# A change to a kernel

A Trainium2 kernel in raw Bass. Each change is traced through the code before it is run; then its result is given, and at the end why.

## The inputs

From the reference program:

~~~python
D_MODEL = 1024
BATCH = 1
SEQ = 256
DEPTH = 1
HEAD_DIM = 64
SB_HEADS = 4
DSA_HEADS = 4
NSA_HEADS = 4
BRANCH_WIDTH = 4 * HEAD_DIM
IDX_HEADS = 4
IDX_DIM = 64
DSA_TOPK = 256
CMP_LEN = 32
CMP_STRIDE = 16
CMP_HIDDEN = 128
SEL_LEN = 64
SEL_TOPN = 16
WINDOW = 512
N_MEM = 256
MEM_HEADS = 4
MEM_HEAD_DIM = 64
D_FF = ((8 * D_MODEL + 3 * 256 - 1) // (3 * 256)) * 256
Q_BLOCK = 128
ROPE_THETA = 10000.0
RMS_EPS = 1e-6
FORCED_SCORE = 1e4
IN_SPLITS = (
    ('q_a', SB_HEADS * HEAD_DIM), ('k_a', SB_HEADS * HEAD_DIM), ('v_a', SB_HEADS * HEAD_DIM),
    ('q_b', DSA_HEADS * HEAD_DIM), ('k_b', HEAD_DIM), ('v_b', HEAD_DIM),
    ('q_idx', IDX_HEADS * IDX_DIM), ('k_idx', IDX_DIM), ('w_idx', IDX_HEADS),
    ('q_c', NSA_HEADS * HEAD_DIM), ('k_cmp', HEAD_DIM), ('v_cmp', HEAD_DIM),
    ('k_sel', HEAD_DIM), ('v_sel', HEAD_DIM), ('k_win', HEAD_DIM), ('v_win', HEAD_DIM),
    ('g_c', NSA_HEADS * 3),
    ('g_merge', 3 * D_MODEL),
)
FOX_HEADS = 8
def setup_inputs(seed=0):
    out = dict(first_inputs(seed))
    for name, value in second_inputs(seed + 1).items():
        if name != "x":
            out[name + "_2"] = value
    return out
def setup_inputs(seed=0):
    import zlib
    import numpy as np
    out = dict(_drawn_inputs(seed))
    spreads = {}
    factors = {'cmp_pos_k': 8.0,
     'cmp_pos_v': 3.814,
     'norm_mem_q': 8.0,
     'norm_mem_kv': 6.516,
     'q_norm_gain_2': 8.0,
     'k_norm_gain_2': 8.0,
     'fox_out_gain_2': 8.0,
     'ret_out_gain_2': 8.0}
    for name, (base, spread) in spreads.items():
        noise = np.random.default_rng([zlib.crc32(name.encode()), seed]).standard_normal(out[name].shape)
        drawn = base * np.exp(spread * noise) if base else spread * noise
        out[name] = __import__('jax').numpy.asarray(drawn.astype(out[name].dtype))
    for name, factor in factors.items():
        out[name] = (out[name] * factor).astype(out[name].dtype)
    return out
~~~

## The kernel

This version passes the check below. Parts that the changes do not touch are left out, as marked.

~~~python
from contextlib import ExitStack
import numpy as np
import concourse.bass as bass
from concourse import mybir
F32 = mybir.dt.float32
F32R = mybir.dt.float32r
ALU = mybir.AluOpType
ACT = mybir.ActivationFunctionType
X = mybir.AxisListType.X
P = 128
T = 256
NT = T // P
D = 1024
KD = D // P
HD = 64
SCALE = HD ** -0.5
EPS = 1e-6
# ... lines 18 to 21 left out
CMP_LEN, CMP_STRIDE, CMP_HIDDEN = 32, 16, 128
NC = (T - CMP_LEN) // CMP_STRIDE + 1
# ... lines 24 to 28 left out
FH, RH, RD = 8, 4, 128
AUG = HD + 2
QA, KA, VA, QB, KB, VB, QI, KI, WI, QC, KCMP, VCMP, KSEL, VSEL, KWIN, VWIN, GC, GM = np.cumsum(
# ... lines 32 to 34 left out
FQ, FK, FV, FOG, FF, RQ, RK, RV, RG = np.cumsum([0, 512, 512, 512, 512, 8, 512, 512, 512]).tolist()
# ... lines 36 to 41 left out
COL_AT = dict(norm_mix=0, norm_mem_kv=8, norm_mem_q=16, norm_ffn=24, b_ada=32, pos_k=80, pos_v=96,
# ... lines 43 to 57 left out
    for n, hd in (("1", HD), ("2", RD)):
# ... lines 59 to 71 left out
GAIN = {0: "norm_mix", 1: "norm_mem_kv", 2: "norm_mem_q", 3: "norm_ffn"}
def plan():
# ... lines 74 to 84 left out
    where = {b: s for s, b in enumerate(blocks)}
    table, raw, split_to = [], [], [0]
    def add(*step):
        table.append(step)
    def split(upto):
        while split_to[0] <= min(upto, len(blocks) - 1):
            s = split_to[0]
            add("round", s)
            add("residue", s)
            raw.append(("split", s))
            split_to[0] += 1
# ... lines 96 to 101 left out
    def block(*b, evac_now=True, ahead=True, hidden_first=False, between=None):
        s = where[b]
        split(s)
        if between:
            add("block", s, 0)
            steps(between)
            add("block", s, 1)
        else:
            add("block", s)
        if hidden and hidden_first:
            add("hidden", hidden.pop(0))
        if ahead:
            split(s + 2)
        if hidden and not hidden_first:
            add("hidden", hidden.pop(0))
        if evac_now and b[0] not in ("up", "out", "mem_o", "ffn_out", "out2", "mlp_out"):
            evac(s)
    def steps(some):
        for step in some:
            if step[0] == "split":
                split(where[step[1:]])
            else:
                if step[0] == "cmp_product" and step[2] == 0:
                    raw.append(("cmp_w1", step[1]))
                add(*step)
                if step[0] == "pv" and step[1] in UNIT_ENDS:
                    add("o_group", UNIT_ENDS[step[1]])
# ... lines 129 to 191 left out
    steps([("suffix", 0), ("rope1", 0)])
    block("proj", 7, between=[("suffix", 1)])
# ... lines 194 to 212 stand in the diff
    block("gate", 8, between=[("cmp_pv",), ("o_group", 1)])
    steps([("pv", 6), ("pv", 7), ("turn_p", 8), ("turn_p", 9), ("scores", 10), ("scores", 11), ("topk", 1, 1)])
    block("gate", 9, between=[("pv", 8), ("pv", 9)])
    steps([("turn_p", 10), ("turn_p", 11), ("scores", 0), ("scores", 1)])
    block("gate", 10, between=[("pv", 10), ("pv", 11)])
# ... lines 218 to 234 stand in the diff
        add("u_split", 1, c)
# ... lines 236 to 246 left out
    evac(where["mem_k",])
# ... lines 248 to 256 stand in the diff
    split_to[0] += 1
# ... lines 258 to 267 stand in the diff
    parts = {"first": table}
# ... lines 269 to 297 left out
    residual(2, 5)
# ... lines 299 to 313 stand in the diff
            more_ada()
    steps([("scores", 16), ("scores", 17)])
    block("proj2", 13)
    steps([("turn_p", 16), ("turn_p", 17), ("scores", 18), ("scores", 19), ("mix_scale", 0, 0)])
    block("proj2", 14, between=[("pv", 16), ("pv", 17)])
    steps([("turn_p", 18), ("turn_p", 19), ("scores", 20), ("scores", 21), ("mix_scale", 0, 1), ("mix_tanh", 0),
           ("ada_bias", 12, 20), ("mod", 1), ("shift", 1)])
    block("proj2", 15, between=[("pv", 18), ("pv", 19), ("mix_gate", 0, 0)])
    steps([("turn_p", 20), ("turn_p", 21), ("scores", 22), ("scores", 23), ("mix_gate", 0, 1), ("mix", 1, 0)])
    block("proj2", 16, ahead=False, between=[("pv", 20), ("pv", 21), ("turn_mixed", 2), ("turn_mixed", 3)])
    steps([("turn_p", 22), ("turn_p", 23), ("mix_tanh", 1), ("mix_scale", 1, 0), ("split", "out2", 3),
           ("mix_gate", 1, 0)])
# ... lines 326 to 347 left out
    for c in range(4):
        add("residual", 4, c)
    return parts, blocks, where, raw
# ... lines 351 to 357 stand in the diff
EXP_ORDER = {u: 4 + n for n, u in enumerate([4, 5, 6, 7, 8, 9, 10, 11, 0, 1, 2, 3] + list(range(12, 24)))}
PV_ORDER = {u: n if u < 16 else n + RH for u, n in EXP_ORDER.items()}
# ... lines 360 to 371 stand in the diff
SMALL = ["c_2", "cmp_w2_k", "cmp_w2_v", "b_forget_2", "q_norm_gain_2", "k_norm_gain_2", "fox_out_gain_2", "ret_out_gain_2"]
# ... lines 373 to 379 left out
    for name, at in COL_AT.items():
# ... lines 381 to 394 left out
    up = np.reshape(w["w_up"][0], (-1, D))
    of = dict(
        proj=lambda j: columns(w["w_in"][0], 256 * j, min(256, PROJ - 256 * j)),
        gate=lambda j: columns(w["w_in"][0], GM + 256 * j),
        mem_k=lambda j: columns(w["w_mem_kv"][0], 0), mem_v=lambda j: columns(w["w_mem_kv"][0], 256),
        mem_q=lambda j: columns(w["w_mem_q"][0], 0), mem_o=lambda j: whole_rows(w["w_mem_o"][0], 0),
        up=lambda j: whole_rows(up, j), out=lambda j: whole_rows(w["w_out"][0], j), ffn_in=ffn_in,
        ffn_out=lambda j: whole_rows(w["w_ffn_out"][0], j),
        proj2=lambda j: columns(w["w_in_2"][0], *PROJ2_BLOCKS[j]),
        out2=lambda j: whole_rows(w["w_out_2"][0], j), mlp_in=lambda j: columns(w["w_mlp_in_2"][0], 256 * j),
# ... lines 405 to 412 left out
def two_blocks_kernel(nc, d, stream, consts_dram, out_dram):
    parts, blocks, where, raw_order = plan()
    table = [step for part in parts.values() for step in part]
    with ExitStack() as ctx:
        names = {}
        def sb(stack, name, shape, dt=F32):
            return stack.enter_context(nc.sbuf_tensor("sb_" + name, shape, dt))
        def sem(name):
            if name not in names:
                names[name] = ctx.enter_context(nc.semaphore(name))
            return names[name]
# ... lines 424 to 429 left out
        u_hi_x = sb(ctx, "u_hi", [P, KD, T + 2], F32R)
        u_lo_x = sb(ctx, "u_lo", [P, KD, T + 2], F32R)
        u_hi, u_lo = u_hi_x[:, :, 0:T], u_lo_x[:, :, 0:T]
# ... lines 433 to 444 left out
        summed = sb(ctx, "summed", [P, 2, T])
        rstd = sb(ctx, "rstd", [P, 7, NT])
        mhalf = sb(ctx, "mhalf", [P, NT * FH])
        neg_max = sb(ctx, "neg_max", [P, 24, 2])
        den = sb(ctx, "den", [P, 24, 2])
        rden = sb(ctx, "rden", [P, 24, 2])
# ... lines 451 to 453 left out
        first = ExitStack()
        s = ExitStack()
        merged_hi, merged_lo = scope(s, ("merged_hi", [P, KD, T], F32R), ("merged_lo", [P, KD, T], F32R))
# ... lines 457 to 459 left out
        mem_t, mem_t_hi, mem_t_lo, turned_hi, turned_lo = scope(s, ("mem_t", [P, KD, T]), ("mem_t_hi", [P, KD, T], F32R),
# ... lines 461 to 470 stand in the diff
        qm_t = qk_t[:, 0:2, :]
        merged = qk_t[:, 4:12, :].rearrange("p (c m) t -> p c (m t)", c=4)
# ... lines 473 to 482 left out
        ret_t, fox_t, proj2, gains, logit, soft, fstat, decays = scope(
            second, ("ret_t", [P, 2 * RH, T]), ("fox_t", [P, 2 * FH, T]), ("proj2", [P, NT, PROJ2]),
            ("gains", [P, 2 * HD + FH + 1024]), ("logit", [P, NT, FH]), ("soft", [P, NT, FH]),
            ("fstat", [P, 5, NT * FH]), ("decays", [P, RH * 2 * P]))
        second.close()
        banks = [ctx.enter_context(nc.psum_tensor(f"bank{b}", [P, 512], F32)) for b in range(8)]
# ... lines 489 to 494 left out
        ident = cst("ident")
        squares_of = work[:, 0:KD * T].rearrange("p (k t) -> p k t", k=KD)
# ... lines 497 to 502 stand in the diff
        scaled = masked[:, :, :].rearrange("p a (b t) -> p (a b) t", b=2)
        o_rows = work[:, 0:NT * 768].rearrange("p (t c) -> p t c", t=NT)
        o_mem = work[:, 0:NT * 256].rearrange("p (t c) -> p t c", t=NT)
# ... lines 506 to 532 left out
        lease, uses, fills = {}, [0] * 8, [0] * 8
        turn_of = {"stream": 0, "score": 0, "turn": 0}
        POOL = {"stream": (0, 1), "score": (4, 5), "turn": (6, 7)}
        def wait_filled(eng, key):
            b, n, _ = lease[key]
            eng.wait_ge(filled[b], n)
            return banks[b]
        def free(ins, key):
            return ins.then_inc(freed[lease[key][0]], 1)
        def wait_evacuated(eng, key):
            b, _, n = lease[key]
            eng.wait_ge(freed[b], n)
# ... lines 545 to 570 left out
        block = ctx.enter_context(nc.Block())
        @block.tensor
        def _(pe):
            def claim(key, bank):
                if bank in POOL:
                    turn_of[bank] ^= 1
                    bank = POOL[bank][turn_of[bank]]
                if uses[bank]:
                    pe.wait_ge(freed[bank], uses[bank])
                uses[bank] += 1
                lease[key] = (bank, fills[bank] + 1, uses[bank])
                stay_warm(banks[bank], IDLE.get(key, 0))
                return banks[bank]
# ... lines 584 to 586 left out
            def fill(ins, key):
# ... lines 588 to 598 stand in the diff
                for i, (a_hi, a_lo, b_hi, b_lo) in enumerate(terms):
# ... lines 600 to 632 left out
            def by_feature(s, key, bank, x_hi, x_lo, ready=None, cut=None):
# ... lines 634 to 645 left out
                        (w_hi[:, k, f], w_lo[:, k, f], x_hi[:, k, :], x_lo[:, k, :]) for k in range(KD)])
# ... lines 647 to 655 stand in the diff
                        for k in range(2):
# ... lines 657 to 665 left out
            def take(s, cut=None):
# ... lines 667 to 699 left out
                else:
# ... lines 701 to 705 left out
                    elif kind == "out2":
                        wait_evacuated(pe, ("turn_mixed", j))
                        part = mixed[:, int(j < 2)]
# ... lines 709 to 715 stand in the diff
# ... lines 716 to 865 left out
                nc.tensor.matmul(ps[:, T:T + P], cst("suffix"), l[:, T:T + P], start=True, stop=True)
                nc.tensor.matmul(ps[:, 0:P], cst("suffix"), l[:, 0:P], start=True, stop=True)
                nc.tensor.matmul(ps[:, P:T], cst("suffix"), l[:, P:T], start=True, stop=False)
                fill(nc.tensor.matmul(ps[:, P:T], ones[:, :], l[:, T:T + P], start=False, stop=True), ("suffix", hd))
# ... lines 870 to 880 left out
                    .then_inc(sem("pv_done"), 1)
# ... lines 882 to 913 left out
            def cmp_kv():
# ... lines 915 to 919 left out
                fill(nc.tensor.matmul(ps[:, HD:2 * HD], hid_v[:, :, :].rearrange("p a b -> p (a b)"), w2v[:, :],
                                      start=True, stop=True), ("cmp_kv",))
            def cmp_scores():
# ... lines 923 to 937 stand in the diff
                ps = claim(("turn_cmp_p",), "turn")
                for t in range(NT):
                    last = nc.tensor.transpose(ps[:, t * P:t * P + P], cmp_in[:, 0, t * P:t * P + P], ident)
                fill(last, ("turn_cmp_p",))
# ... lines 942 to 955 stand in the diff
                n = T if kind == "mem" else P * (t + 1)
                tok = slice(t * P, t * P + P)
                if u == 4:
                    wait_evacuated(pe, ("turn_qk", 3))
                if u == 0:
                    wait_evacuated(pe, ("turn_qk", 6))
# ... lines 962 to 964 left out
                if u == 16:
                    for c in range(8):
                        wait_evacuated(pe, ("turn_fox", c))
# ... lines 968 to 992 left out
            def pv(u):
# ... lines 994 to 1000 left out
                if u == 16:
                    wait_evacuated(pe, ("block", where["proj2", PROJ2_LAST[FV]]))
                wait_evacuated(pe, ("turn_p", u))
                for m in range(2):
                    at = HD * {"b": 4 * t + 2 * i + m, "c": 2 * i + m, "mem": 4 * t + 2 * i + m, "fox": 2 * i + m}[kind]
                    for kt in range(keys):
# ... lines 1007 to 1012 left out
                        last = nc.tensor.matmul(banks[O_BANK[g]][:, at:at + HD], p, v,
# ... lines 1014 to 1031 stand in the diff
                for t in range(NT):
                    last = nc.tensor.transpose(ps[:, FH * t:FH * t + FH], logit_t[:, t * P:t * P + P],
                                               ident[0:FH, 0:FH])
                fill(last, ("forget",))
            def forget_sum():
# ... lines 1037 to 1069 left out
            def ret_pv(hd):
# ... lines 1071 to 1079 left out
                nc.tensor.matmul(o1, w[:, T:T + P], proj2[:, 1, c:c + RD], start=False, stop=True) \
                    .then_inc(sem("pv_done"), 1)
            def turn_mixed(c):
# ... lines 1083 to 1089 left out
                fill(last, ("turn_mixed", c))
# ... lines 1091 to 1097 stand in the diff
        def _(act):
            chain = [0]
            def link(ins):
                chain[0] += 1
                ins.then_inc(sem("act_chain"), 1)
                act.wait_ge(sem("act_chain"), chain[0])
            def first_round(c):
                n = slice(512 * c, 512 * c + 512)
                act.wait_ge(sem(f"first{c}_loaded"), 16)
                nc.scalar.copy(hi[:, 0, n], raw[:, 0, n]).then_inc(sem("first_hi"), 1)
            def round_half(i):
                n = slice(BLOCK // 2 * i, BLOCK // 2 * (i + 1))
                act.wait_ge(sem(f"half{i}_loaded"), 16)
                nc.scalar.copy(hi[:, 1, n], raw[:, 1, n]).then_inc(sem("hi_ready" if i else "half_hi"), 1)
# ... lines 1112 to 1227 left out
                        act.wait_ge(sem("pv_done"), hd + i - 2)
# ... lines 1229 to 1236 left out
            def gates_c():
                wait_evacuated(act, ("turn_tail",))
                nc.scalar.activation(gate_c[:, :, :, :].rearrange("p t h g -> p t (h g)"), proj[:, :, GC:GC + 12],
                                     ACT.Tanh, scale=0.5).then_inc(sem("gate_c_tanh"), 1)
            def cmp_hidden(i):
                act.wait_ge(sem("cmp_poly_ready"), i + 1)
                nc.scalar.activation(hid_t[:, i, 0:NC], hid_t[:, i, 0:NC], ACT.Tanh,
# ... lines 1244 to 1251 stand in the diff
                nc.scalar.activation(s, s, ACT.Exp).then_inc(sem("cmp_exp_done"), 1)
# ... lines 1253 to 1255 left out
            def scores(u):
# ... lines 1257 to 1259 left out
                if q < 6 or u in (16, 17):
                    act.wait_ge(sem("pv_done"), PV_ORDER[u] - 1)
                src, by = masked[:, q % 2, :], 1.0
                if kind == "mem":
                    src, by = wait_filled(act, ("scores", u)), mem_scale[:, t:t + 1]
# ... lines 1265 to 1269 left out
            def turn_p(u):
                kind, t, _ = UNITS[u]
                n, q = 2 * P * (NT if kind == "mem" else t + 1), EXP_ORDER[u]
                ps = wait_filled(act, ("turn_p", u))
                if kind != "mem":
                    act.wait_ge(sem("pv_done"), PV_ORDER[u] - 1)
# ... lines 1276 to 1278 left out
            def turn_to(dst, key):
# ... lines 1280 to 1286 stand in the diff
            def merge(i, c):
# ... lines 1288 to 1291 left out
            def forget():
                wait_evacuated(act, ("forget",))
# ... lines 1294 to 1296 left out
            def turn_fox(i):
                ps = wait_filled(act, ("turn_fox", i))
                free(nc.scalar.copy(fox_t[0:AUG, 2 * i:2 * i + 2, :],
                                    ps[0:AUG, :].rearrange("p (m n) -> p m n", m=2)), ("turn_fox", i))
            def turn_ret(i):
                ps = wait_filled(act, ("turn_ret", i))
                free(nc.scalar.copy(ret_t[:, 2 * i:2 * i + 2, :], ps[:, :].rearrange("p (m n) -> p m n", m=2)),
                     ("turn_ret", i))
            def mix_tanh(part):
                src, dst = ((RG, RQ), (FOG, FOG))[part]
                wait_evacuated(act, ("block", where["proj2", PROJ2_LAST[src]]))
                nc.scalar.activation(proj2[:, :, dst:dst + 512], proj2[:, :, src:src + 512], ACT.Tanh, scale=0.5) \
                    .then_inc(sem("mix_tanh"), 1)
            run({"first_round": first_round, "round_half": round_half, "round": round_block, "evac": evac, "ssq": ssq, "u_split": u_split,
                 "u_norm": u_norm, "shift": shift, "evac_raw": evac_raw, "rstd_row": rstd_row, "c_act": c_act_,
# ... lines 1312 to 1318 stand in the diff
            chain = [0]
            def link(ins):
# ... lines 1321 to 1329 stand in the diff
                for m in ((5, 4) if n == 5 else (n,)):
# ... lines 1331 to 1333 left out
            def merge(i, c):
                if i == 1:
                    dst = merged[:, c, :]
                    wait_evacuated(pool, ("up", UP_ORDER[1], c))
                    nc.gpsimd.tensor_tensor(dst, dst, part_of(c), ALU.add) \
                        .then_inc(sem("branch_merged"), 1)
# ... lines 1340 to 1346 stand in the diff
            chain = [0]
            def link(ins):
                chain[0] += 1
                ins.then_inc(sem("dve_chain"), 1)
                dve.wait_ge(sem("dve_chain"), chain[0])
            tt, ts, stt = nc.vector.tensor_tensor, nc.vector.tensor_scalar, nc.vector.scalar_tensor_tensor
            def f32(ap):
                return ap.bitcast(F32)
            def over(ap, n):
                shape = list(ap.shape) + [n]
                return ap.unsqueeze(len(shape) - 1).broadcast_to(shape)
            def first_residue(c):
                n = slice(512 * c, 512 * c + 512)
                dve.wait_ge(sem("first_hi"), c + 1)
                tt(lo[:, 0, n], raw[:, 0, n], f32(hi[:, 0, n]), ALU.subtract).then_inc(sem("first_lo"), 1)
# ... lines 1362 to 1512 left out
            def wait_turn_hi(key):
                turned[0] += 1
                dve.wait_ge(sem("turn_hi"), turned[0])
                return banks[lease[key][0]]
            def turn_to(up, dst, key):
# ... lines 1518 to 1526 stand in the diff
            def weigh_cols():
# ... lines 1528 to 1530 left out
            def rope(x, a, b, cos, sin, nsin):
                shape = list(x.shape)
# ... lines 1533 to 1537 left out
            def rope1(g):
                c0, heads, last_block = ((QB, 5, 4), (QI, 5, 5), (QC, 5, 7), (KSEL, 2, 8))[g]
                wait_evacuated(dve, ("turn_tail",) if last_block == 8 else ("block", where["proj", last_block]))
# ... lines 1541 to 1603 left out
            def turn_cmp(i):
# ... lines 1605 to 1614 left out
                nc.vector.tensor_copy(x[:, :, NC], cols[:, c:c + 16]).then_inc(sem("cmp_in_ready"), 1)
            def cmp_hidden(i):
# ... lines 1617 to 1622 left out
                link(tt(y, x[:, 0:NC], x[:, 0:NC], ALU.mult))
# ... lines 1624 to 1629 stand in the diff
                ts(hid_k[:, :], hid_t[:, 0, 0:NC], 0.5, None, ALU.mult)
                ts(hid_v[:, :, 0:NC], hid_t[:, 1, 0:NC].unsqueeze(1).broadcast_to([P, 4, NC]), 0.5, None,
                   ALU.mult).then_inc(sem("cmp_hid_ready"), 1)
            def cmp_scores():
                key = ("cmp_scores",)
                ps = wait_filled(dve, key)
                src = ps[:, 0:8 * 16].rearrange("p (t h n) -> p t h n", t=NT, h=4)
# ... lines 1637 to 1662 left out
            def scores(u):
# ... lines 1664 to 1677 left out
                dst = masked[:, q % 2, 0:2 * n].rearrange("p (s n) -> p s n", s=2)
                src = ps[:, 0:2 * n].rearrange("p (s n) -> p s n", s=2)
# ... lines 1680 to 1685 left out
            def inverse_den(u0, n):
                d = den[:, u0:u0 + n, :].rearrange("p u s -> p (u s)")
# ... lines 1688 to 1693 stand in the diff
                    ps = wait_filled(dve, key)
                    for t in range(NT):
                        last = tt(o_rows[:, t, 512:768].rearrange("p (h c) -> p h c", h=4),
                                  ps[:, t * 256:t * 256 + 256].rearrange("p (h c) -> p h c", h=4),
# ... lines 1698 to 1706 stand in the diff
                         key)
                elif g in (3, 4):
# ... lines 1709 to 1717 left out
                    dst = o_rows[:, t, 512:768].rearrange("p (h c) -> p h c", h=4)
# ... lines 1719 to 1735 stand in the diff
                    if t == 0:
                        for c in range(8):
                            wait_evacuated(dve, ("turn_fox", c))
# ... lines 1739 to 1744 left out
            def merge(i, c):
# ... lines 1746 to 1749 left out
                dst = merged[:, c, :]
# ... lines 1751 to 1755 left out
                if i == 2:
# ... lines 1757 to 1767 stand in the diff
                   f32(merged_hi[:, two, :].rearrange("p m n -> p (m n)")), ALU.subtract) \
                    .then_inc(sem("merged_split"), 1)
            def residual(i, c):
# ... lines 1771 to 1791 left out
            def ada(j):
# ... lines 1793 to 1798 left out
                ins.then_inc(sem("ada_ready"), 1)
# ... lines 1800 to 1804 left out
            def modulation(i):
                new = mod[:, 24 * i + 8:24 * i + 16]
                if i == 0:
                    gain = cols[:, COL_AT["norm_final"]:COL_AT["norm_final"] + KD]
                    ins = stt(scale1[:, i, :], new, 1.0, gain, ALU.add, ALU.mult)
                else:
                    ins = ts(scale1[:, i, :], new, 1.0, None, ALU.add)
                ins.then_inc(sem("mod_ready"), 1)
# ... lines 1813 to 1819 stand in the diff
                c = (FQ, FK)[s]
# ... lines 1821 to 1824 left out
            def fox_norm(s):
                dve.wait_ge(sem("head_rstd"), s + 1)
# ... lines 1827 to 1873 left out
                dve.wait_ge(sem("pv_done"), PV_RET + hd - 1)
# ... lines 1875 to 1890 left out
                dve.wait_ge(sem("head_rstd"), i + 1)
# ... lines 1892 to 1897 left out
            def mix_gate(part, t):
# ... lines 1899 to 1906 left out
# ... lines 1907 to 1917 stand in the diff
        @block.sync
        def _(sp):
            def load(dst, src, signal):
                sp.dma_start(dst, src).then_inc(sem(signal) if isinstance(signal, str) else signal, 16)
# ... lines 1922 to 1992 left out
~~~

## The check

Each version is built for the chip and then run in the instruction-level simulator with its race detector on. The run must end, and the outputs must be finite and agree with the reference within bounds. A version can fail by a data race, a semaphore race, a deadlock, NaN or inf, wrong values, a read of memory that it has not written, or a refusal by the build. The simulator fills memory that was never written with NaN and refuses most reads of bytes that still belong to an earlier tile.

## Change 1, to the kernel above

~~~diff
--- before.py
+++ after.py
@@ -194,19 +194,19 @@
     steps([("pv_stick", 0), ("stick", 2)])
     block("proj", 8)
     steps([("pv_stick", 1), ("stick", 3)])
-    block("gate", 0, between=[("turn_qk", 4), ("turn_tail",), ("gates_c",), ("rope1", 2)])
-    steps([("suffix", 2), ("turn_qk", 5), ("rope1", 3)])
-    block("gate", 1, between=[("suffix", 3)])
-    steps([("pv_stick", 2), ("turn_cmp", 0)])
-    block("gate", 2, between=[("pv_stick", 3), ("o_group", 0), ("turn_cmp", 1), ("index", 0)])
+    block("gate", 0, ahead=False, between=[("turn_qk", 4), ("turn_tail",)])
+    steps([("suffix", 2), ("split", "gate", 2), ("turn_qk", 5), ("gates_c",), ("rope1", 2)])
+    block("gate", 1, ahead=False, between=[("suffix", 3)])
+    steps([("pv_stick", 2), ("split", "gate", 3), ("turn_cmp", 0)])
+    block("gate", 2, between=[("pv_stick", 3), ("o_group", 0), ("turn_cmp", 1), ("index", 0), ("rope1", 3)])
     steps([("cmp_product", 0, 0)])
     block("gate", 3, between=[("cmp_product", 0, 1), ("cmp_hidden", 0)])
     steps([("cmp_product", 1, 0), ("topk", 0, 0)])
     block("gate", 4, between=[("cmp_product", 1, 1), ("cmp_hidden", 1), ("cmp_hid",)])
-    steps([("index", 1), ("topk", 0, 1)])
-    block("gate", 5, between=[("turn_qk", 2), ("turn_qk", 3), ("turn_o", 0)])
-    steps([("scores", 4), ("scores", 5), ("cmp_kv",)])
-    block("gate", 6, between=[("cmp_scores",)])
+    steps([("index", 1)])
+    block("gate", 5, between=[("turn_qk", 2), ("turn_qk", 3), ("cmp_kv",)])
+    steps([("scores", 4), ("scores", 5), ("turn_o", 0)])
+    block("gate", 6, between=[("cmp_scores",), ("topk", 0, 1)])
     steps([("turn_p", 4), ("turn_p", 5), ("scores", 6), ("scores", 7)])
     block("gate", 7, between=[("pv", 4), ("pv", 5), ("turn_cmp_p",), ("turn_qk", 6), ("topk", 1, 0)])
     steps([("turn_p", 6), ("turn_p", 7), ("scores", 8), ("scores", 9)])
@@ -218,17 +218,18 @@
     steps([("turn_p", 0), ("turn_p", 1), ("scores", 2), ("scores", 3)])
     block("gate", 11, between=[("pv", 0), ("pv", 1)])
     steps([("turn_p", 2), ("turn_p", 3)])
-    block("up", 0, between=[("pv", 2), ("pv", 3), ("turn_o", 2)])
-    add("turn_o", 1)
-    for c in range(4):
-        add("merge", 0, c)
-    block("up", 2, ahead=False)
-    add("merge", 1, 0), add("merge", 1, 1)
+    block("up", 0, ahead=False, between=[("merge", 0, 0), ("merge", 0, 1), ("pv", 2), ("pv", 3), ("turn_o", 2),
+                                         ("merge", 0, 2), ("split", "up", 1), ("merge", 0, 3)])
+    block("up", 2, ahead=False, between=[("merge", 1, 0), ("merge", 1, 1), ("turn_o", 1)])
     split(where["out", 0])
     add("merge", 1, 2), add("merge", 1, 3)
     block("up", 1, ahead=False)
-    for c in range(4):
+    add("merge", 2, 0), add("merge", 2, 1), add("merged_lo", 0)
+    split(where["out", 1])
+    add("merged_lo", 1)
+    for c in (2, 3):
         add("merge", 2, c)
+        add("merged_lo", c)
     block("out", 0)
     block("out", 1)
     for c in range(4):
@@ -248,9 +249,9 @@
     block("mem_q", ahead=False, between=[("ssq_cols", 2), ("rstd", 2), ("split", "mem_o")])
     add("round", where["ffn_in", 0])
     add("mem_v", 0)
-    add("scores", 12), add("scores", 13)
+    for u in range(12, 16):
+        add("scores", u)
     add("mem_v", 1)
-    add("scores", 14), add("scores", 15)
     add("mem_v", 2)
     raw.append(("split", where["ffn_in", 0]))
     add("residue", where["ffn_in", 0])
@@ -258,10 +259,11 @@
     evac(where["mem_v",])
     for u in range(12, 16):
         add("turn_p", u)
-    for u in range(12, 16):
-        add("pv", u)
-    add("o_group", 5)
-    add("turn_o", 3)
+    add("pv", 12), add("pv", 13)
+    add("o_mem", 0)
+    add("pv", 14), add("pv", 15)
+    add("o_mem", 1)
+    add("turn_mem", 0), add("turn_mem", 1)
     split(where["ffn_in", 1])
     block("mem_o", ahead=False)
     residual(1, 3)
@@ -299,15 +301,17 @@
     shifted(5, where["proj2", 0])
     after = {0: [], 1: [("rope2", 0)], 2: [("diag", 4)], 3: [("rstd_row", 4), ("rope2", 1)],
              4: [("turn_ret", 0), ("turn_ret", 1)],
-             5: [("turn_ret", 2), ("turn_ret", 3), ("fox_square", 0), ("final_norm",)],
-             7: [("fox_square", 1), ("fox_norm", 0)],
-             8: [("forget",), ("fox_norm", 1)], 9: [("ret_scores", 0), ("ret_scores", 1), ("log_f",)],
-             10: [("forget_sum",), ("ret_pv", 0), ("ret_pv", 1), ("ret_scores", 2), ("ret_scores", 3)],
-             11: [("ret_pv", 2), ("ret_pv", 3)] + [("turn_fox", i) for i in range(8)] + [("o_group", 8)],
+             5: [("turn_ret", 2), ("turn_ret", 3), ("forget",), ("final_norm",)],
+             6: [("fox_square", 0), ("log_f",)], 7: [("forget_sum",), ("fox_norm", 0)],
+             8: [("fox_square", 1), ("ret_scores", 0), ("ret_scores", 1)],
+             9: [("fox_norm", 1)],
+             10: [("ret_pv", 0), ("ret_pv", 1), ("ret_scores", 2), ("ret_scores", 3)],
+             11: [("ret_pv", 2), ("ret_pv", 3), ("o_group", 8)],
              12: [("mix", 0, 0)]}
+    inside = {11: [("turn_fox", i) for i in range(4)], 12: [("turn_fox", i) for i in range(4, 8)]}
     for j in range(13):
         if j:
-            block("proj2", j)
+            block("proj2", j, between=inside.get(j))
         for step in after.get(j, ()):
             add(*step)
         if j in (4, 6, 10, 11):
@@ -351,7 +355,7 @@
 UNITS = [("b", t, hp) for t in range(NT) for hp in range(2)] + [("c", t, h) for t in range(NT) for h in range(4)]
 UNITS += [("mem", t, hp) for t in range(NT) for hp in range(2)] + [("fox", t, hp) for t in range(NT) for hp in range(4)]
 GROUP = {"b": lambda t: 2, "c": lambda t: 3 + t, "mem": lambda t: 5, "fox": lambda t: 6 + t}
-UNIT_ENDS = {7: 3, 11: 4, 3: 2, 15: 5, 19: 6, 23: 7}
+UNIT_ENDS = {7: 3, 11: 4, 3: 2, 19: 6, 23: 7}
 RSTD_ORDER = {0: 0, 1: 1, 2: 2, 3: 3, 5: 4, 4: 5, 6: 6}
 RESIDUAL = {2: "out", 3: "mem_o", 5: "ffn_out", 6: "out2"}
 ROW_SLOT = {0: 0, 1: 1, 3: 2, 5: 0, 4: 1, 6: 2}
@@ -360,12 +364,13 @@
 PV_RET = EXP_ORDER[16]
 BLOCK_AT = plan()[2]
 MEM_Q, FFN_0, PROJ2_0, MLP_0 = (BLOCK_AT[b] for b in (("mem_q",), ("ffn_in", 0), ("proj2", 0), ("mlp_in", 0)))
-IDLE = {("block", 0): 16, ("mem_o", 0): 5}
+IDLE = {("block", 0): 16, ("mem_o", 0): 3}
+OUT2_BANK = (4, 0, 1, 2)
 O_BANK = {0: 2, 1: 2, 3: 3, 4: 2, 2: 3, 5: 3, 6: 2, 7: 3, 8: 2, 9: 3}
 TURNS = [("QA", 0), ("KA", 2), ("QC", 4), ("KSW", 6), ("QI", 8), ("KIB", 10), ("QB", 12)]
 S_QA, S_KA, S_QC, S_KSW, S_QI, S_KI, S_KB, S_QB = 0, 2, 4, 6, 8, 10, 11, 12
-PROJ2_BLOCKS = [(c + i, 256) for c in (RQ, RK, FQ, FK) for i in (0, 256)] + [(FF, FH)] + \
-    [(c + i, 256) for c in (RV, FV, RG, FOG) for i in (0, 256)]
+PROJ2_BLOCKS = [(c + i, 256) for c in (RQ, RK) for i in (0, 256)] + [(FF, FH)] + \
+    [(c + i, 256) for c in (FQ, FK, RV, FV, RG, FOG) for i in (0, 256)]
 FF_BLOCK = PROJ2_BLOCKS.index((FF, FH))
 PROJ2_LAST = {c: max(j for j, b in enumerate(PROJ2_BLOCKS) if c <= b[0] < c + 512)
               for c in (RQ, RK, FQ, FK, RV, RG, FV, FOG)}
@@ -461,10 +466,10 @@
                                           ("mem_t_lo", [P, KD, T], F32R), ("turned_hi", [P, 2, T], F32R),
                                           ("turned_lo", [P, 2, T], F32R))
         s.close()
-        gates, qk_t, km_t, vm, sel_neg, cmp_in, kc_t, vc, w2k, w2v, hid_x, hid_t, hid_k, hid_v, cmp_s, cmp_m, \
+        gates, qk_t, km_t, vm, sel_neg, cmp_in, kc_bd, w2k, w2v, hid_x, hid_t, hid_k, hid_v, cmp_s, cmp_m, \
             cmp_d, gate_c, idx_w, best = scope(
                 first, ("gates", [P, 24, T]), ("qk_t", [P, 14, T]), ("km_t", [P, 2, T]), ("vm", [P, 2, T]),
-                ("sel_neg", [P, NT, T]), ("cmp_in", [P, 2, 256]), ("kc_t", [P, NC]), ("vc", [P, HD]),
+                ("sel_neg", [P, NT, T]), ("cmp_in", [P, 2, 256]), ("kc_bd", [P, 2, 16]),
                 ("w2k", [P, 2, HD]), ("w2v", [P, HD]), ("hid_x", [P, 2, 16]), ("hid_t", [P, 2, 16]),
                 ("hid_k", [P, NC]), ("hid_v", [P, 4, 32]), ("cmp_s", [P, NT, 4, NC]), ("cmp_m", [P, 8]),
                 ("cmp_d", [P, 8]), ("gate_c", [P, NT, 4, 3]), ("idx_w", [P, NT, 4]), ("best", [P, 8]))
@@ -497,6 +502,7 @@
         fox_out = work[:, 0:NT * D].rearrange("p (t c) -> p t c", t=NT)
         diag = prob[:, 0, 0:T].rearrange("p (t q) -> p t q", t=NT)
         bias = summed[:, 0, 0:2]
+        vc_bd = summed[:, 0, :]
         tail_t = summed[0:TAIL, 1, :]
         logit_t = summed[0:FH, 1, :]
         before_relu = prob_t[:, 0, :]
@@ -588,11 +594,6 @@
                 b = lease[key][0]
                 fills[b] += 1
                 ins.then_inc(filled[b], 1)
-            apart = [0]
-            def rows_apart(ins):
-                apart[0] += 1
-                ins.then_inc(sem("rows_apart"), 1)
-                pe.wait_ge(sem("rows_apart"), apart[0])
             pe.wait_ge(sem("ones_set"), 1)
             def product(out, terms):
                 n = len(terms)
@@ -647,9 +648,11 @@
                 return last
             def accumulate(s, cut, group, x_hi, x_lo, k0, first, last_one):
                 w_hi, w_lo = weights(s)
+                def bank_of(c):
+                    return OUT2_BANK[c] if group == "out2" else c
                 for c in half(4, cut):
                     key = (group, c)
-                    ps = claim(key, c) if first and key not in lease else banks[c]
+                    ps = claim(key, bank_of(c)) if first and key not in lease else banks[bank_of(c)]
                     for m in range(2):
                         f = slice((2 * c + m) * P, (2 * c + m + 1) * P)
                         out = ps[:, m * T:m * T + T]
@@ -709,7 +712,8 @@
                         args = (part[:, 0], part[:, 1], 2 * (j % 2), j == 2, j == 1)
                     elif kind == "mem_o":
                         claim((kind, 0), 0)
-                        wait_evacuated(pe, ("turn_o", 3))
+                        for t in range(NT):
+                            wait_evacuated(pe, ("turn_mem", t))
                         args = (mem_t_hi, mem_t_lo, 0, True, True)
                     else:
                         n = 11 if kind == "ffn_out" else 16
@@ -923,15 +927,12 @@
                 wait_evacuated(pe, ("cmp_kv",))
                 wait_evacuated(pe, ("turn_qk", 2))
                 ps = claim(("cmp_scores",), "score")
-                for odd in range(2):
-                    r = slice(HD * odd, HD * odd + HD)
-                    for t in range(NT):
-                        for m in range(2):
-                            at = 16 * (4 * t + 2 * m + odd)
-                            last = nc.tensor.matmul(ps[:, at:at + NC], qk_t[r, S_QC + m, t * P:t * P + P],
-                                                    kc_t[r, :], start=True, stop=True)
-                    if not odd:
-                        rows_apart(last)
+                both = kc_bd[:, :, :].rearrange("p a n -> p (a n)")
+                for t in range(NT):
+                    for m in range(2):
+                        at = 16 * (4 * t + 2 * m)
+                        last = nc.tensor.matmul(ps[:, at:at + 32], qk_t[:, S_QC + m, t * P:t * P + P], both,
+                                                start=True, stop=True)
                 fill(last, ("cmp_scores",))
             def turn_cmp_p():
                 pe.wait_ge(sem("cmp_p_ready"), 1)
@@ -942,14 +943,9 @@
             def cmp_pv():
                 wait_evacuated(pe, ("turn_cmp_p",))
                 ps = claim(("o", 1), O_BANK[1])
-                for hd in range(4):
-                    for t in range(NT):
-                        r = slice(32 * hd, 32 * hd + NC)
-                        at = HD * (4 * t + hd)
-                        last = nc.tensor.matmul(ps[:, at:at + HD], cmp_in[r, 1, t * P:t * P + P], vc[r, :],
-                                                start=True, stop=True, tile_position=(32 * hd, 0))
-                    if hd < 3:
-                        rows_apart(last)
+                for t in range(NT):
+                    last = nc.tensor.matmul(ps[:, t * T:t * T + T], cmp_in[:, 1, t * P:t * P + P], vc_bd,
+                                            start=True, stop=True)
                 fill(last, ("o", 1))
             def scores(u):
                 kind, t, i = UNITS[u]
@@ -1014,18 +1010,22 @@
                                                 start=(kt == 0), stop=(kt == keys - 1))
                 last.then_inc(sem("pv_done"), 1)
             def turn_o(c):
-                if c in (0, 3):
-                    wait_evacuated(pe, ("o", 0 if c == 0 else 5))
-                elif c == 1:
-                    wait_evacuated(pe, ("o", 2))
+                if c < 2:
+                    wait_evacuated(pe, ("o", 2 * c))
                 else:
                     pe.wait_ge(sem("branch_c_done"), NT)
                 ps = claim(("turn_o", c), "turn")
                 for m in range(2):
                     for t in range(NT):
-                        x = o_mem[:, t, m * P:m * P + P] if c == 3 else o_rows[:, t, 256 * c + m * P:256 * c + m * P + P]
+                        x = o_rows[:, t, 256 * c + m * P:256 * c + m * P + P]
                         last = nc.tensor.transpose(ps[:, m * T + t * P:m * T + t * P + P], x, ident)
                 fill(last, ("turn_o", c))
+            def turn_mem(t):
+                pe.wait_ge(sem("o_mem_ready"), t + 1)
+                ps = claim(("turn_mem", t), "turn")
+                for m in range(2):
+                    last = nc.tensor.transpose(ps[:, m * P:m * P + P], o_mem[:, t, m * P:m * P + P], ident)
+                fill(last, ("turn_mem", t))
             def forget():
                 ps = claim(("forget",), "turn")
                 wait_evacuated(pe, ("block", where["proj2", FF_BLOCK]))
@@ -1091,7 +1091,7 @@
             run(dict(block=take, mem_v=mem_v, raw=raw_product, ssq_cols=ssq_cols, rstd_row=rstd_row, turn_qk=turn_qk, turn_tail=turn_tail, stick=stick, suffix=suffix,
                      pv_stick=pv_stick, index=index, turn_cmp=turn_cmp, cmp_product=cmp_product, cmp_kv=cmp_kv,
                      cmp_scores=cmp_scores, turn_cmp_p=turn_cmp_p, cmp_pv=cmp_pv, scores=scores, turn_p=turn_p,
-                     pv=pv, turn_o=turn_o, forget=forget, forget_sum=forget_sum,
+                     pv=pv, turn_o=turn_o, turn_mem=turn_mem, forget=forget, forget_sum=forget_sum,
                      turn_fox=turn_fox, turn_ret=turn_ret, ret_scores=ret_scores, ret_pv=ret_pv,
                      turn_mixed=turn_mixed))
         @block.scalar
@@ -1244,8 +1244,13 @@
                                      scale=float(np.sqrt(2 / np.pi))).then_inc(sem("cmp_tanh_ready"), 1)
             def cmp_kv():
                 ps = wait_filled(act, ("cmp_kv",))
-                nc.scalar.copy(kc_t[:, :], ps[:, 0:NC])
-                free(nc.scalar.copy(vc[:, :], ps[:, HD:2 * HD]), ("cmp_kv",))
+                for i in range(2):
+                    r = slice(HD * i, HD * i + HD)
+                    nc.scalar.copy(kc_bd[r, i, 0:NC], ps[r, 0:NC])
+                for hd in range(4):
+                    r = slice(32 * hd, 32 * hd + 32)
+                    last = nc.scalar.copy(vc_bd[r, HD * hd:HD * hd + HD], ps[r, HD:2 * HD])
+                free(last, ("cmp_kv",))
             def cmp_scores():
                 act.wait_ge(sem("cmp_shifted"), 1)
                 s = cmp_s[:, :, :, :].rearrange("p t h n -> p (t h n)")
@@ -1280,7 +1285,11 @@
                 ps = wait_filled(act, key)
                 nc.scalar.copy(dst, ps[:, :].rearrange("p (m n) -> p m n", m=2)).then_inc(sem("turn_hi"), 1)
             def turn_o(c):
-                turn_to((turned_hi[:, :, :], u_hi[:, 2:4, :], u_hi[:, 4:6, :], mem_t_hi[:, 0:2, :])[c], ("turn_o", c))
+                turn_to((turned_hi[:, :, :], u_hi[:, 2:4, :], u_hi[:, 4:6, :])[c], ("turn_o", c))
+            def turn_mem(t):
+                ps = wait_filled(act, ("turn_mem", t))
+                nc.scalar.copy(mem_t_hi[:, 0:2, t * P:t * P + P], ps[:, 0:T].rearrange("p (m n) -> p m n", m=2)) \
+                    .then_inc(sem("turn_hi"), 1)
             def turn_mixed(c):
                 two = slice(2 * (c % 2), 2 * (c % 2) + 2)
                 turn_to(mixed[:, int(c < 2), 0, two, :], ("turn_mixed", c))
@@ -1312,7 +1321,7 @@
                  "turn_qk": turn_qk, "turn_tail": turn_tail, "stick": stick, "suffix": suffix, "gates_c": gates_c,
                  "cmp_hidden": cmp_hidden,
                  "cmp_kv": cmp_kv, "cmp_scores": cmp_scores, "turn_cmp_p": turn_cmp_p, "scores": scores,
-                 "turn_p": turn_p, "turn_o": turn_o, "turn_mixed": turn_mixed, "merge": merge,
+                 "turn_p": turn_p, "turn_o": turn_o, "turn_mem": turn_mem, "turn_mixed": turn_mixed, "merge": merge,
                  "forget": forget, "turn_fox": turn_fox, "turn_ret": turn_ret, "mix_tanh": mix_tanh})
         @block.gpsimd
         def _(pool):
@@ -1321,9 +1330,6 @@
                 chain[0] += 1
                 ins.then_inc(sem("pool_chain"), 1)
                 pool.wait_ge(sem("pool_chain"), chain[0])
-            def inverse_root(dst, src, n):
-                link(nc.gpsimd.tensor_scalar(src, src, n * EPS, None, ALU.add))
-                return nc.gpsimd.tensor_tensor(dst, src, mhalf[:, 0:src.shape[-1]], ALU.pow)
             nc.gpsimd.memset(ones[:, :], 1.0).then_inc(sem("ones_set"), 1)
             link(nc.gpsimd.memset(mhalf[:, :], -0.5))
             def rstd_of(n):
@@ -1340,7 +1346,8 @@
             def head_stat(i):
                 n = NT * FH if i < 2 else FH
                 pool.wait_ge(sem("head_squares"), i + 1)
-                inverse_root(fstat[:, i, 0:n], fstat[:, i, 0:n], RD if i == 2 else HD).then_inc(sem("head_rstd"), 1)
+                x = fstat[:, i, 0:n]
+                nc.gpsimd.tensor_tensor(x, x, mhalf[:, 0:n], ALU.pow).then_inc(sem("head_rstd"), 1)
             run(dict(rstd=rstd_of, merge=merge, fox_square=head_stat, mix=lambda part, t: head_stat(2 + part + t)))
         @block.vector
         def _(dve):
@@ -1518,9 +1525,14 @@
                 ps = wait_turn_hi(key)
                 free(tt(dst, ps[:, :].rearrange("p (m n) -> p m n", m=2), f32(up), ALU.subtract), key)
             def turn_o(c):
-                up = (turned_hi[:, :, :], u_hi[:, 2:4, :], u_hi[:, 4:6, :], mem_t_hi[:, 0:2, :])[c]
-                dst = (turned_lo[:, :, :], u_lo[:, 2:4, :], u_lo[:, 4:6, :], mem_t_lo[:, 0:2, :])[c]
+                up = (turned_hi[:, :, :], u_hi[:, 2:4, :], u_hi[:, 4:6, :])[c]
+                dst = (turned_lo[:, :, :], u_lo[:, 2:4, :], u_lo[:, 4:6, :])[c]
                 turn_to(up, dst, ("turn_o", c))
+            def turn_mem(t):
+                key, tok = ("turn_mem", t), slice(t * P, t * P + P)
+                ps = wait_turn_hi(key)
+                free(tt(mem_t_lo[:, 0:2, tok], ps[:, 0:T].rearrange("p (m n) -> p m n", m=2),
+                        f32(mem_t_hi[:, 0:2, tok]), ALU.subtract), key)
             def turn_mixed(c):
                 part, two = mixed[:, int(c < 2)], slice(2 * (c % 2), 2 * (c % 2) + 2)
                 turn_to(part[:, 0, two, :], part[:, 1, two, :], ("turn_mixed", c))
@@ -1624,6 +1636,8 @@
                 link(ts(y, y, 0.044715, 1.0, ALU.mult, ALU.add))
                 tt(y, y, x[:, 0:NC], ALU.mult).then_inc(sem("cmp_poly_ready"), 1)
             def cmp_hid():
+                nc.vector.memset(kc_bd[:, :, :], 0.0)
+                nc.vector.memset(vc_bd, 0.0)
                 link(nc.vector.memset(hid_v[:, :, :], 0.0))
                 dve.wait_ge(sem("cmp_tanh_ready"), 2)
                 link(stt(hid_t[:, :, 0:NC], hid_t[:, :, 0:NC], 1.0, hid_x[:, :, 0:NC], ALU.add, ALU.mult))
@@ -1688,6 +1702,22 @@
                 r = rden[:, u0:u0 + n, :].rearrange("p u s -> p (u s)")
                 link(nc.vector.reciprocal(r, d))
                 return r
+            def o_tile(dst, ps, r, t):
+                return tt(dst.rearrange("p (m i c) -> p i m c", m=2, i=2),
+                          ps[:, t * 256:t * 256 + 256].rearrange("p (i m c) -> p i m c", i=2, m=2),
+                          over(r[:, 4 * t:4 * t + 4].rearrange("p (i m) -> p i m", i=2), HD), ALU.mult)
+            def o_mem_(t):
+                dve.wait_ge(sem("pv_done"), 18 + 2 * t)
+                r = rden[:, 12:16, :].rearrange("p u s -> p (u s)")
+                if t == 0:
+                    for u in range(12, 16):
+                        free(nc.vector.engine_nop(), ("scores", u))
+                    inverse_den(12, 4)
+                ins = o_tile(o_mem[:, t, :], banks[O_BANK[5]], r, t)
+                ins.then_inc(sem("o_mem_ready"), 1)
+                if t:
+                    dve.wait_ge(sem("o_mem_ready"), 2)
+                    free(nc.vector.engine_nop(), ("o", 5))
             def o_group(g):
                 key = ("o", g)
                 if g == 1:
@@ -1698,9 +1728,9 @@
                                   over(cmp_d[:, 4 * t:4 * t + 4], HD), ALU.mult)
                     free(last, key)
                     return
-                done = {0: 4, 3: 8, 4: 12, 2: 16, 5: 20, 8: 24, 6: 28, 7: 32}[g]
+                done = {0: 4, 3: 8, 4: 12, 2: 16, 8: 24, 6: 28, 7: 32}[g]
                 dve.wait_ge(sem("pv_done"), done)
-                if g in (0, 2, 5, 8):
+                if g in (0, 2, 8):
                     ps = banks[O_BANK[g]]
                 if g == 0:
                     free(ts(o_rows[:, :, 0:256], ps[:, :].rearrange("p (t c) -> p t c", t=NT), 0.5, None, ALU.mult),
@@ -1719,17 +1749,11 @@
                     link(tt(dst, dst, x[:, :, 0, :], ALU.add))
                     tt(dst, dst, x[:, :, 1, :], ALU.add).then_inc(sem("branch_c_done"), 1)
                     dve.wait_ge(sem("branch_c_done"), t + 1)
-                elif g in (2, 5):
-                    for u in range(12, 16) if g == 5 else ():
-                        free(nc.vector.engine_nop(), ("scores", u))
-                    r = inverse_den(0 if g == 2 else 12, 4)
-                    if g == 2:
-                        link(ts(r, r, 0.5, None, ALU.mult))
+                elif g == 2:
+                    r = inverse_den(0, 4)
+                    link(ts(r, r, 0.5, None, ALU.mult))
                     for t in range(NT):
-                        dst = o_rows[:, t, 256:512] if g == 2 else o_mem[:, t, :]
-                        last = tt(dst.rearrange("p (m i c) -> p i m c", m=2, i=2),
-                                  ps[:, t * 256:t * 256 + 256].rearrange("p (i m c) -> p i m c", i=2, m=2),
-                                  over(r[:, 4 * t:4 * t + 4].rearrange("p (i m) -> p i m", i=2), HD), ALU.mult)
+                        last = o_tile(o_rows[:, t, 256:512], ps, r, t)
                     free(last, key)
                 elif g in (6, 7):
                     t = g - 6
@@ -1757,11 +1781,7 @@
                     wait_evacuated(dve, key)
                     dve.wait_ge(sem("branch_merged"), c + 1)
                     tt(dst, dst, x, ALU.add).then_inc(sem("all_merged"), 1)
-                    if c:
-                        merged_residue(c - 1)
-                    if c == 3:
-                        merged_residue(3)
-            def merged_residue(c):
+            def merged_lo_(c):
                 dve.wait_ge(sem("merged_hi_ready"), c + 1)
                 two = slice(2 * c, 2 * c + 2)
                 tt(merged_lo[:, two, :].rearrange("p m n -> p (m n)"), merged[:, c, :],
@@ -1813,7 +1833,8 @@
                 dve.wait_ge(sem("mod_ready"), i + 1)
             def squares(x, scratch, dst, n, last=True):
                 link(tt(scratch, x, x, ALU.mult))
-                ins = nc.vector.tensor_reduce(dst, scratch.rearrange("p (h c) -> p h c", c=n), X, ALU.add)
+                link(nc.vector.tensor_reduce(dst, scratch.rearrange("p (h c) -> p h c", c=n), X, ALU.add))
+                ins = ts(dst, dst, n * EPS, None, ALU.add)
                 if last:
                     ins.then_inc(sem("head_squares"), 1)
             def fox_square(s):
@@ -1907,11 +1928,12 @@
                 last.then_inc(sem("mix_done"), 1)
             run({"first_round": first_residue, "round_half": half_residue, "residue": residue, "evac": evac, "scale": scale, "hidden": hidden, "u_split": u_split,
                  "ssq_sum": ssq_sum, "rstd": rstd_of, "diag": diag_of, "u_norm": u_norm, "shift": shift,
-                 "evac_raw": evac_raw, "turn_o": turn_o,
+                 "evac_raw": evac_raw, "turn_o": turn_o, "turn_mem": turn_mem,
                  "turn_mixed": turn_mixed, "weigh_cols": weigh_cols, "rope1": rope1, "stick": stick, "suffix": suffix,
                  "index": index, "topk": topk, "turn_cmp": turn_cmp, "cmp_hidden": cmp_hidden, "cmp_hid": cmp_hid,
                  "cmp_scores": cmp_scores, "gates_c": gates_c_, "turn_cmp_p": turn_cmp_p, "scores": scores,
-                 "o_group": o_group, "merge": merge, "residual": residual,
+                 "o_group": o_group, "merge": merge, "merged_lo": merged_lo_, "residual": residual,
+                 "o_mem": o_mem_,
                  "final_norm": final_norm, "ada": ada, "ada_bias": ada_bias, "mod": modulation,
                  "fox_square": fox_square, "fox_norm": fox_norm, "forget": forget, "log_f": log_f, "forget_sum": forget_sum,
                  "rope2": rope2, "ret_scores": ret_scores, "mix": mix, "mix_scale": mix_scale, "mix_gate": mix_gate})
~~~

### Trace

1. Hunks in order.
- Plan 194: moves `rope1`, `gates_c`, splits, `cmp_kv`, `turn_o 0`, `topk`.
- Plan 218: merges go inside `up` blocks; new step `merged_lo`.
- Plan 248: scores 12 to 15 are issued together.
- Plan 258: `o_mem 0/1` and `turn_mem 0/1` replace `o_group 5` and `turn_o 3`.
- Plan 299: fox and ret steps are reordered; `turn_fox` goes inside blocks 11 and 12.
- Constants: `UNIT_ENDS` loses 15; new `OUT2_BANK`; the FF block becomes `proj2` 4.
- SBUF: `kc_bd` replaces `kc_t` and `vc`; `vc_bd = summed[:, 0, :]`.
- PE: `rows_apart` removed; `bank_of`; `mem_o` waits on `turn_mem`; full-row `cmp_scores` and `cmp_pv`; new `turn_mem`.
- ACT: `cmp_kv` writes the diagonal blocks; new `turn_mem`.
- Pool: `inverse_root` removed, only the pow stays.
- DVE: `turn_mem`; memsets in `cmp_hid`; `o_tile`, `o_mem_`; `merged_lo_`; EPS add in `squares`.
- New semaphore: `o_mem_ready`.

2. `cmp_scores` shapes. NC = (256-32)//16+1 = 15. `both` is [128, 32]. `at` runs 0, 32, 64, 96, so columns 0 to 127 are written, which matches `ps[:, 0:8 * 16]`. Block i of `kc_bd` is nonzero only on rows 64i to 64i+63, so head 2m+i lands at 16*(4t+2m+i), as before. Column 15 of each block is zero. All matmuls use 128 rows, so no two row tiles remain and `rows_apart` has nothing left to separate.

3. `cmp_pv`. The output `ps[:, t*T:t*T+T]` puts head hd at 64*(4t+hd), the old `at`. Rows 32hd+15 to 32hd+31 now take part. Those rows of `vc_bd` come from `hid_v` columns 15 to 31, zeroed by `memset(hid_v)`, so they are zero. Is `cmp_in[:, 1]` finite there? It comes from a full 128-column transpose of `cmp_in[:, 0]`; the lines that fill and evacuate it are left out.

4. Are the memsets ordered before ACT's copies? `memset(kc_bd)` and `memset(vc_bd)` precede `link(memset(hid_v))` on DVE, and the later `cmp_hid_ready` increment follows that wait. ACT copies only after `wait_filled(act, ("cmp_kv",))`. PE's wait inside `cmp_kv` is left out, but the passing code needed `hid_v` there. Readers wait with `wait_evacuated(pe, ("cmp_kv",))`, freed on the last copy. ACT's copies start at partitions 0, 32, 64 and 96 with equal source and destination rows. `vc_bd` shares bytes with `bias = summed[:, 0, 0:2]`; the users of `bias` are left out.

5. `o_mem_`, the waits. `EXP_ORDER` gives units 12 to 15 the values 16 to 19, and `PV_ORDER` equals them. So `pv_done` reads 17, 18, 19, 20 after pv 12, 13, 14, 15, which agrees with the old `done` entry `5: 20`. `o_mem_(0)` runs `dve.wait_ge(sem("pv_done"), 18 + 2 * t)`, which is 18: it passes when pv 13 completes. `o_mem_(1)` waits for 20.

6. Which bank does each side touch after the count 18? Units 12 and 13 have t = 0, units 14 and 15 have t = 1. All four have `GROUP["mem"]` = 5 and `O_BANK[5]` = 3. In `pv`, `at = HD * (4t + 2i + m)`:
- pv 12 writes columns 0 to 127 and pv 13 writes 128 to 255.
- pv 14 writes 256 to 383 and pv 15 writes 384 to 511.
- DVE's `o_tile(o_mem[:, 0, :], banks[O_BANK[5]], r, 0)` reads bank 3, columns 0 to 255, on all 128 partitions.

The columns are disjoint, but the bank and all four quadrants are shared.

7. Does anything order DVE's read against pv 14 and pv 15? PE has no `o_mem` step, so its stream is pv 12, 13, 14, 15, then `turn_mem 0`. The printed waits of pv 14 are `wait_evacuated(pe, ("turn_p", u))`, freed on ACT's side, and a `u == 16` case that does not apply. `o_mem_ready` is first awaited in `turn_mem`, after pv 15 has been issued. `("o", 5)` is freed only under `if t:`, after pv 15. A fresh claim of bank 3 at u = 14 would wait for a free that needs `pv_done` 20, so the passing code cannot hold one. Lines 994 to 1000 are left out, and the diff does not touch them; they cannot name the new semaphore. In the other direction, DVE's t = 0 read waits only for 18 and for its own `link` of the reciprocal. No edge exists either way.

8. Consequence. The Trainium skill, "PSUM — Partial Sum Buffer", states that two engines on one bank and quadrant at once collide even on disjoint columns, that the hardware does not arbitrate, and that PSUM must be guarded by bank rather than by address. The old code read bank 3 only after the count 20. The new t = 0 read is unordered with the matmul writes of pv 14 and 15: a bank conflict, present in the synchronisation on every schedule.

9. `o_mem_(0)` reads `den` of units 14 and 15 in `inverse_den(12, 4)` and frees their score banks. Have those exps finished? All four `scores` steps and all four `turn_p` steps precede pv 12 in the plan. ACT's queue is strict FIFO: it runs scores 12 to 15, then `turn_p 12`, whose free pv 12 awaits. PE's `turn_p 15` also precedes pv 12; its wait on the exp is left out. The count 18 therefore comes after them as far as printed. Four score units on the two-bank pool (4, 5) with frees only at this point existed before; the bank choice for mem scores is left out.

10. `turn_mem`. PE waits `o_mem_ready` ≥ t+1, one increment per tile from DVE alone, so values 1 and 2 are unambiguous. The two claims alternate between banks 6 and 7. ACT writes `mem_t_hi[:, 0:2, tok]` and raises `turn_hi`; DVE's `wait_turn_hi` counts in the same plan order, then frees. `mem_o` waits for both keys. The final nop follows `wait_ge(o_mem_ready, 2)`, so the free is a true completion signal.

11. `squares` and `head_stat`. The reduce is now linked before `ts(dst, dst, n * EPS, ...)`, and `head_squares` rides on that add. The old factor was HD for i < 2 and RD only for i = 2; the new one is each caller's `n`, and the callers are left out. With `last=False` the add carries no increment, and the next call's link covers it in queue order.

12. `merged_lo` and `OUT2_BANK`. `merged_lo c` follows `merge 2 c` in the plan for each c, and waits `merged_hi_ready` ≥ c+1. `out2` chunk 0 moves to bank 4 through `claim`, which waits on `freed`. Scores 22 and 23 precede the `out2 3` split, so that claim has a free to wait for. `("forget",)` after block 5 follows `FF_BLOCK` = 4; `fox_square 0` after block 6 and `fox_square 1` after block 8 follow the last FQ and FK blocks.

13. Weighing. The printed lines show one fault: DVE's read of bank 3 at `pv_done` 18 against PE's writes by pv 14 and 15, with no semaphore between them. The `summed` alias, the padded `cmp_in` rows and the reordered plan depend on omitted lines and show no fault as printed. The forecast is a data race in the form of a PSUM bank conflict in `o_mem_(0)`.

Verdict before the run: it fails with a data race (chance of passing: 17 in 100).

### Result

The version failed with a data race.

~~~text
PsumBankConflict: PSUM bank conflict (core 0): DVE READ(bank3) and the earlier PE WRITE(bank3) both use PSUM bank 3, partitions 0-31, and nothing orders them: the earlier instruction is PE instruction #1748 and engine DVE is only synchronized with PE instructions through #1740.
Prior Instruction I-2071 :  PE Matmult out=[dt.float32@bank3_set+448:[[512, 128], [1, 64]]] in=[dt.float32@sb_vm_set+448:[[512, 128], [1, 64]], dt.float32@sb_work_set+1920:[[2112, 128], [1, 128]]] start_tensor_calc=False stop_tensor_calc=True tile_size=(128, 128) tile_position=(0, 0)  update:S[pv_done]++1
Current Instruction I-8545 : DVE TensorTensor wait:S[dve_chain]>=99 out=[dt.float32@sb_work_set:[[2112, 128], [64, 2], [128, 2], [1, 64]]] in=[dt.float32@bank3_set:[[512, 128], [1, 256]], dt.float32@sb_rden_set+24:[[48, 128], [1, 4], [0, 64]]] op=AluOpType.mult  update:S[o_mem_ready]++1
~~~

## Trying a fix

Steps 6 to 8 found this. The message's PE write at `bank3_set+448` is the m = 1 half of `pv` 15; the DVE read of columns 0 to 255 is `o_mem_(0)`. DVE is synchronized through PE #1740, eight matmuls short of #1748. `pv` 14 must wait for `o_mem_ready` 1, which keeps the per-tile normalisation.

~~~diff
--- before.py
+++ after.py
@@ -997,4 +997,6 @@
                 if u == 16:
                     wait_evacuated(pe, ("block", where["proj2", PROJ2_LAST[FV]]))
+                if u == 14:
+                    pe.wait_ge(sem("o_mem_ready"), 1)
                 wait_evacuated(pe, ("turn_p", u))
                 for m in range(2):
~~~

DVE raises `o_mem_ready` to 1 on the tile 0 read itself, so `pv` 14 and 15 write bank 3 after it. That read needs only `pv_done` 18, reached before the new wait, so no cycle appears. The second increment follows `pv_done` 20, hence the new wait. Left-out lines of `pv` and the reordered second half, with `OUT2_BANK` and `squares`, could still hold a fault that this one hid, but most evidence favours a pass. Chance of passing: 82 in 100.

The patched version passed the check.

The pass confirms that one wait cures the conflict: `pv` 14 and 15 now follow the tile 0 read. The order is needed while both tiles share bank 3. It gives up the overlap of that read with `pv` 14 and 15, but keeps the per-tile evacuation and transposes. Raising the first wait in `o_mem_` to 20 would also order the two sides, but it would hold the tile 0 read back until `pv` 15, as before the change. The patched version was not run on a chip. The forecast left unprinted lines of `pv` open.

## Why change 1 failed

The rule is in the Trainium skill, "PSUM — Partial Sum Buffer": two engines on one bank and quadrant must be ordered, even on disjoint columns. Before the change the entry `5: 20` in `done` held the whole read back until the last mem matmul.

A chip would be harmed if the accesses overlap in time: the page reports status 1004 and mostly wrong reads.

The trace in hindsight. One remark is false. Step 9 says that four score units on the two-bank pool (4, 5), freed only at this point, existed before. On that pool the third claim would wait in `claim` for a free that comes only after pv 15, so PE would deadlock. The earlier kernel passed, so the mem scores cannot all take their banks from that pool; the verdict did not rest on this remark. Steps 6 and 7 decided it, and they hold. Step 7 leaned on unprinted lines of `pv`; steps 3, 4, 9, 11 and 12 also rested on left-out lines. The trace named no second fault, and the runs showed none. The patched version keeps the `summed` alias, the padded `cmp_in` rows, the early `inverse_den(12, 4)`, the moved EPS add and `OUT2_BANK`, so those doubts are settled for the simulator only.

To carry over. When one PSUM evacuation is split so that part of it starts at a lower semaphore count, list the matmuls still to be issued after that count and check their bank and quadrants, not their columns. An early read needs a bank, or quadrants of the bank, that those writes do not touch, or an ordering against them.
